# A change to a kernel

A Trainium2 kernel in raw Bass. Each change is traced through the code before it is run; then its result is given, and at the end why.

## The inputs

From the reference program:

~~~python
D_MODEL = 1024
BATCH = 1
SEQ = 1024
DEPTH = 1
HEAD_DIM = 64
CONV_WIDTH = D_MODEL // 2
CONV_K = 3
N_Q_HEADS = (D_MODEL // 2) // HEAD_DIM
N_KV_HEADS = 2
Q_PER_KV = N_Q_HEADS // N_KV_HEADS
ATTN_WIDTH = N_Q_HEADS * HEAD_DIM
KV_WIDTH = N_KV_HEADS * HEAD_DIM
MIX_WIDTH = CONV_WIDTH + ATTN_WIDTH
IN_WIDTH = 3 * CONV_WIDTH + ATTN_WIDTH + 2 * KV_WIDTH
WINDOW = 128
BLOCK = 128
N_BUCKETS = 32
MAX_DISTANCE = 128
N_EXPERTS = 32
TOP_K = 4
D_FF = D_MODEL
SWIGLU_LIMIT = 7.0
SWIGLU_ALPHA = 1.702
MOE_BLOCK = 128
EPS = 1e-5
kernel_name = "hymba_conv_swa_sink_t5_moe_block"
_drawn_inputs = setup_inputs
def setup_inputs(seed: int = 0) -> dict:
    key = jax.random.key(seed)
    ks = jax.random.split(key, 20)
    f32 = jnp.float32
    nrm = lambda k, shape, s: jax.random.normal(k, shape, f32) * s
    return {
        "x": nrm(ks[0], (BATCH, SEQ, D_MODEL), 1.0),
        "norm_mix": 1.0 + nrm(ks[1], (DEPTH, D_MODEL), 0.02),
        "w_in": nrm(ks[2], (DEPTH, D_MODEL, IN_WIDTH), D_MODEL ** -0.5),
        "b_in": nrm(ks[3], (DEPTH, IN_WIDTH), 0.02),
        "conv_w": nrm(ks[4], (DEPTH, CONV_K, CONV_WIDTH), CONV_K ** -0.5),
        "q_norm": 1.0 + nrm(ks[5], (DEPTH, HEAD_DIM), 0.02),
        "k_norm": 1.0 + nrm(ks[6], (DEPTH, HEAD_DIM), 0.02),
        "sinks": nrm(ks[7], (DEPTH, N_Q_HEADS), 1.0),
        "rel_bias": nrm(ks[8], (N_BUCKETS, N_Q_HEADS), 0.1),
        "out_norm_conv": 1.0 + nrm(ks[9], (DEPTH, CONV_WIDTH), 0.02),
        "out_norm_attn": 1.0 + nrm(ks[10], (DEPTH, ATTN_WIDTH), 0.02),
        "w_out": nrm(ks[11], (DEPTH, MIX_WIDTH, D_MODEL), MIX_WIDTH ** -0.5),
        "b_out": nrm(ks[12], (DEPTH, D_MODEL), 0.02),
        "norm_ffn": 1.0 + nrm(ks[13], (DEPTH, D_MODEL), 0.02),
        "w_router": nrm(ks[14], (DEPTH, D_MODEL, N_EXPERTS), D_MODEL ** -0.5),
        "b_router": nrm(ks[15], (DEPTH, N_EXPERTS), 0.01),
        "w1": nrm(ks[16], (DEPTH, N_EXPERTS, D_MODEL, 2 * D_FF), D_MODEL ** -0.5),
        "b1": nrm(ks[17], (DEPTH, N_EXPERTS, 2 * D_FF), 0.02),
        "w2": nrm(ks[18], (DEPTH, N_EXPERTS, D_FF, D_MODEL), D_FF ** -0.5),
        "b2": nrm(ks[19], (DEPTH, N_EXPERTS, D_MODEL), 0.02),
    }
def setup_inputs(seed=0):
    import zlib
    import numpy as np
    out = dict(_drawn_inputs(seed))
    spreads = {}
    factors = {'sinks': 5.325, 'b1': 6.852, 'b2': 7.921}
    for name, (base, spread) in spreads.items():
        noise = np.random.default_rng([zlib.crc32(name.encode()), seed]).standard_normal(out[name].shape)
        drawn = base * np.exp(spread * noise) if base else spread * noise
        out[name] = __import__('jax').numpy.asarray(drawn.astype(out[name].dtype))
    for name, factor in factors.items():
        out[name] = (out[name] * factor).astype(out[name].dtype)
    return out
~~~

## The kernel

This version passes the check below. Parts that the changes do not touch are left out, as marked.

~~~python
from contextlib import ExitStack
import numpy as np
import concourse.bass as bass
from concourse import mybir
ALU = mybir.AluOpType
ACT = mybir.ActivationFunctionType
F32 = mybir.dt.float32
BF16 = mybir.dt.bfloat16
I32 = mybir.dt.int32
U32 = mybir.dt.uint32
AX_X = mybir.AxisListType.X
P = 128
D = 1024
S = 1024
NB = S // P
KD = D // P
CW = 512
# ... lines 18 to 22 left out
AW = NH * HD
# ... lines 24 to 28 left out
NE = 32
TOP_K = 4
LIMIT = 7.0
ALPHA = 1.702
EPS = 1e-5
MASKED = -1e30
CAP = 256
SIZE_STEP = 8
SIZES = tuple(range(P, 209, SIZE_STEP)) + (CAP,)
TILE = 32
TILES = 3
SLIM = TILES * TILE
PIECES = 12
P1 = 8
LOADS = PIECES // 2
PW = 256
LW = 2 * PW
W1_LOADS = P1 // 2
Q = 32
RING = 6
REL_W = 384
C_ID, C_TRI, C_IOTA, C_ONES, C_E, C_PART, C_TOK, C_HOT = 0, 128, 256, 512, 640, 672, 673, 721
C_STACK = 689
# ... lines 52 to 77 left out
    def __init__(self, sem, unit=1, credit=0):
        self.sem, self.unit, self.credit = sem, unit, credit
# ... lines 80 to 83 left out
    def __init__(self, sem, per, credit=0):
        self.sem, self.per, self.credit, self.unit = sem, per, credit * per, 1
    def of(self, done_before, t):
        return done_before + (t + 1 + self.credit)
class Steps:
    def __init__(self, sem, per):
        self.sem, self.per, self.n = sem, per, 0
    def did(self, ins):
        ins.then_inc(self.sem, 1)
        self.n += 1
    def value(self, t):
        return t * self.per + self.n
# ... lines 96 to 101 left out
def mixer(nc, x_rows, out_rows, h2_rows, rel_rows, norm_mix, w_in, b_in, conv_w, q_norm, k_norm, sinks,
# ... lines 103 to 105 left out
    with ExitStack() as ctx:
        def sb(name, shape, dt=F32):
            return ctx.enter_context(nc.sbuf_tensor(name, shape, dt))
        def ps(name, shape):
            return ctx.enter_context(nc.psum_tensor(name, shape, F32))
        all_sems = []
        def sem(name):
            all_sems.append(ctx.enter_context(nc.semaphore(name)))
            return all_sems[-1]
        credited = []
        def event(name, unit=1, credit=0):
            e = Event(sem(name), unit, credit)
            if credit:
                credited.append(e)
            return e
# ... lines 121 to 310 left out
        def wait(eng, e, t):
            eng.wait_ge(e.sem, e.of(t))
        @block.sync
        def _(sp):
# ... lines 315 to 336 left out
            for i in range(2):
                first = CW + i * AW // 2
# ... lines 339 to 750 left out
        def _(pe):
# ... lines 752 to 778 left out
            def project_conv(t, c, parts=range(3)):
                pe.wait_ge(conv_w_loaded[c // 2], 48)
                for j in parts:
                    for k in range(KD):
                        first = j * CW + c * P
# ... lines 784 to 902 left out
def experts(nc, h2_rows, out_rows, w1, b1, w2, b2, cst, tri_b, ones_b, picked, gates, before, token, limits, marks):
# ... lines 904 to 913 left out
    with ExitStack() as ctx:
        def sb(name, shape, dt=F32):
            return ctx.enter_context(nc.sbuf_tensor(name, shape, dt))
        def ps(name, shape):
            return ctx.enter_context(nc.psum_tensor(name, shape, F32))
        def sem(name):
            return ctx.enter_context(nc.semaphore(name))
        credited = []
        def event(name, unit=1, credit=0):
            e = Event(sem(name), unit, credit)
            if credit:
                credited.append(e)
            return e
        def wait(eng, e, t):
            eng.wait_ge(e.sem, e.of(t))
        w_slot = sb("w_slot", [P, LOADS, KD, 2 * PW])
        b1T = sb("b1T", [P, 2 * P1, NE])
        b2T = sb("b2T", [P, KD, NE])
        b1_cur = sb("b1_cur", [P, 2 * P1])
        b2_cur = sb("b2_cur", [P, KD])
# ... lines 934 to 939 stand in the diff
        job_row = sb("job_row", [1, 2 * P], I32)
        jobs = sb("jobs", [1, 3], I32)
        iota_b = sb("iota_b", [P, CAP], BF16)
        place_cur = sb("place_cur", [P, NB])
        match = sb("match", [P, NB, CAP], BF16)
# ... lines 945 to 950 left out
        gate_cur = sb("gate_cur", [P, 2])
        idx_cur = sb("idx_cur", [P, 2], I32)
        x_got = sb("x_got", [P, 2, D])
        xT = sb("xT", [P, KD, CAP])
        glu = sb("glu", [P, 3, CAP])
        lin = sb("lin", [P, 3, CAP])
        sig = sb("sig", [P, 3, CAP])
        act_T = sb("act_T", [P, P1, CAP])
        act_rows = sb("act_rows", [P, 2 * PW])
        yT = sb("yT", [P, KD, CAP])
        b2_rows = yT[:].rearrange("p m n -> p (m n)")[:, 0:D]
        y_rows = sb("y_rows", [P, 2, D])
# ... lines 963 to 975 left out
        earlier = sb("earlier", [P, P])
        order = sb("order", [P, P], BF16)
        ends = sb("ends", [1, COLUMNS + WORDS], I32)
        ended, started, first, held, size, past, slim = (
# ... lines 980 to 984 left out
        ps_flat = [u[:].rearrange("p u n -> p (u n)") for u in ps_unit]
# ... lines 986 to 1001 left out
        rstep = Steps(sem("routing_step"), 0)
# ... lines 1003 to 1011 left out
        gathered_a = event("gathered_a", 16)
        gathered_b = event("gathered_b", 16)
# ... lines 1014 to 1018 left out
        unit_read = [event(f"unit_read{p}", 1, 1) for p in range(PIECES)]
        b1_ready = event("b1_ready")
        list_held = event("list_held")
        cur_ready = event("cur_ready")
# ... lines 1023 to 1035 left out
        hid_read = [event(f"hid_read{c}", 1, 1) for c in range(W1_LOADS)]
        out_read = [event(f"out_read{m}", 1, 1) for m in range(2)]
        min_ready = [event(f"min_ready{c}") for c in range(W1_LOADS)]
        sigmoid_ready = [event(f"sigmoid_ready{c}") for c in range(W1_LOADS)]
        gated_ready = [event(f"gated_ready{c}") for c in range(W1_LOADS)]
        rows_ready = [event(f"rows_ready{c}") for c in range(W1_LOADS)]
        actT_ready = [event(f"actT_ready{c}") for c in range(W1_LOADS)]
        def rounds(name, per, credit=0):
            e = Rounds(sem(name), per, credit)
            if credit:
# ... lines 1046 to 1057 stand in the diff
        slim_turned = rounds("slim_rows_turned", TILES)
# ... lines 1059 to 1065 stand in the diff
        TABLES = 6
        block = ctx.enter_context(nc.Block())
        def job_loop(eng):
            eng.wait_ge(experts_read, 1)
            eng.wait_ge(table_ready, TABLES)
            n = eng.value_load(jobs[0:1, 0:1], min_val=1, max_val=most_jobs)
            return eng.Fori(0, n)
        def job_counts(eng):
            eng.wait_ge(experts_read, 1)
            eng.wait_ge(table_ready, TABLES)
            wide = eng.value_load(ends[0:1, last_size - 1:last_size], min_val=0, max_val=most_jobs)
            slim_jobs = eng.value_load(jobs[0:1, 2:3], min_val=0, max_val=most_jobs)
            narrow_jobs = eng.value_load(jobs[0:1, 1:2], min_val=0, max_val=most_jobs)
            full = eng.value_load(ends[0:1, len(SIZES):COLUMNS], min_val=0, max_val=most_jobs)
            return wide, slim_jobs, narrow_jobs, full
        def wait_round(eng, e, jobs_done, t):
            eng.wait_ge(e.sem, e.of(jobs_done * e.per, t))
# ... lines 1083 to 1087 left out
        def expert_of(eng, q):
            return eng.value_load(job_row[0:1, bass.ds(q, 1)], min_val=0, max_val=NE - 1)
        def size_at(q):
            return job_row[0:1, bass.ds(q + P, 1)]
        def size_of(eng, q):
            return eng.value_load(size_at(q), min_val=0, max_val=last_size)
        @block.sync
        def _(sp):
            def load_pieces(i, e):
                w, first = (w1, 2 * i * PW) if 2 * i < P1 else (w2, (2 * i - P1) * PW)
                src = w[0, e, :, first:first + 2 * PW].rearrange("o (k p) f -> p (o k) f", p=P)
# ... lines 1099 to 1104 stand in the diff
                    e = expert_of(sp, q)
                    for i in range(LOADS):
                        wait(sp, w_used[i], q - 1)
                        load_pieces(i, bass.ds(e, 1))
            with sp.If(slim_jobs > 0):
                with sp.Fori(0, slim_jobs) as s:
                    q = s + wide
                    e = expert_of(sp, q)
                    for i in range(W1_LOADS):
# ... lines 1114 to 1131 stand in the diff
                    e = expert_of(sp, q)
                    for i in range(LOADS):
                        wait(sp, w_used[i], q - 1)
                        load_pieces(i, bass.ds(e, 1))
                        if i == W1_LOADS - 1:
                            wait(sp, hid_read[W1_LOADS - 1], t + slim_jobs - 1)
                            src = b1[0, bass.ds(e, 1), :].rearrange("o f -> (o f)")
                            sp.dma_start(b1_row[:], src.partition_broadcast(P)).then_inc(b1_loaded.sem, 16)
                    wait(sp, out_read[1], t + slim_jobs - 1)
                    src = b2[0, bass.ds(e, 1), :].rearrange("o f -> (o f)")
                    sp.dma_start(b2_row[:], src.partition_broadcast(P)).then_inc(b2_loaded.sem, 16)
        @block.gpsimd
        def _(pool):
            pool.dma_start(y_rows[0:NE, 0, :], b1[0, :, 0:D]).then_inc(pool_moved.sem, 16)
            pool.dma_start(y_rows[0:NE, 1, :], b1[0, :, D:2 * D]).then_inc(rows_moved.sem, 16)
            pool.dma_start(b2_rows[0:NE, :], b2[0]).then_inc(pool_moved.sem, 16)
            for e in credited:
                pool.sem_inc(e.sem, e.unit * e.credit)
            for e in credited_rounds:
# ... lines 1151 to 1156 left out
            def second_block(size, move):
                (small, a), (middle, b), (_, c) = second_rows
                with pool.If(size > small):
                    with pool.If(size > middle):
# ... lines 1161 to 1169 left out
            def get(done, i, n):
                nc.gpsimd.indirect_dma_start(
                    out=x_got[0:n, i, :], out_offset=None, in_=h2_rows,
                    in_offset=bass.IndirectOffsetOnAxis(ap=idx_next[0:n, i:i + 1], axis=0)).then_inc(done.sem, 16)
            def gather(t):
                get(gathered_a, 0, P)
                second_block(size_of(pool, t), lambda n: get(gathered_b, 1, n))
            def scatter(t):
                def put(i, n):
                    nc.gpsimd.indirect_dma_start(
                        out=out_rows, out_offset=bass.IndirectOffsetOnAxis(ap=idx_cur[0:n, i:i + 1], axis=0),
                        in_=y_rows[0:n, i, :], in_offset=None, compute_op=ALU.add).then_inc(pool_moved.sem, 16)
                put(0, P)
                second_block(size_of(pool, t), lambda n: put(1, n))
            pool.wait_ge(buffers, 1)
# ... lines 1185 to 1190 stand in the diff
                    wait(pool, xT_ready, q)
                    wait(pool, idx_ready, q + 1)
                    carry_wait(q, 0)
                    gather(q + 1)
                    wait(pool, pool_moved, q - 1)
# ... lines 1196 to 1198 left out
            with pool.If(slim_jobs > 0):
                with pool.Fori(0, slim_jobs) as s:
                    q = s + wide
# ... lines 1202 to 1204 left out
                    get(gathered_a, 0, P)
                    wait(pool, rows_moved, s - 1)
                    wait(pool, out_read[1], s)
                    carry_wait(q, 1)
                    nc.gpsimd.indirect_dma_start(
                        out=out_rows, out_offset=bass.IndirectOffsetOnAxis(ap=idx_cur[0:SLIM, 0:1], axis=0),
                        in_=y_rows[0:SLIM, 0, :], in_offset=None, compute_op=ALU.add).then_inc(rows_moved.sem, 16)
            with pool.If(narrow_jobs > 0):
                with pool.Fori(0, narrow_jobs) as t:
# ... lines 1214 to 1219 left out
                    wait(pool, out_read[1], t + slim_jobs)
                    carry_wait(q, 1)
                    nc.gpsimd.indirect_dma_start(
                        out=out_rows, out_offset=bass.IndirectOffsetOnAxis(ap=idx_cur[:, 0:1], axis=0),
                        in_=y_rows[:, 0, :], in_offset=None, compute_op=ALU.add).then_inc(rows_moved.sem, 16)
            pool.wait_ge(gathered_a.sem, 16)
            wait(pool, pool_moved, wide - 1)
            wait(pool, rows_moved, narrow_jobs + slim_jobs - 1)
        @block.scalar
        def _(act):
            nc.scalar.copy(gate_parts[:, :, 0, :], gates[:]).then_inc(parts_cast[0], 1)
            nc.scalar.copy(iota_b[:], cst[:, C_IOTA:C_IOTA + CAP]).then_inc(counters_copied, 1)
            act.wait_ge(parts_left[0], 1)
            nc.scalar.copy(gate_parts[:, :, 1, :], other[:]).then_inc(parts_cast[1], 1)
            nc.scalar.copy(entry[:, :, 0], cst[:, C_TOK:C_TOK + NB]).then_inc(counters_copied, 1)
            nc.scalar.copy(entry[:, :, 1], cst[:, C_TOK + NB:C_TOK + 2 * NB]).then_inc(counters_copied, 1)
            for bank in ps_flat:
                nc.scalar.activation(bank, cst[:, 0:2 * CAP], ACT.Copy, scale=0.0).then_inc(units_cleared, 1)
# ... lines 1238 to 1243 left out
            nc.scalar.activation(b1_units[:, :, 1, :], turned[:, :, 1, :], ACT.Identity,
                                 bias=cst[:, C_ONES:C_ONES + 1]).then_inc(biases_read, 1)
# ... lines 1246 to 1251 left out
            def wide_job(q):
                e = expert_of(act, q)
                wait(act, unit_read[PIECES - 1], q - 1)
                nc.scalar.copy(b2_cur[:], b2T[:, :, bass.ds(e, 1)].rearrange("p m o -> p (m o)")).then_inc(b2_ready.sem, 1)
                for p in range(P1):
                    wait(act, glu_ready[p], q)
                    nc.scalar.activation(sig[:, p % 3, :], glu[:, p % 3, :], ACT.Sigmoid,
                                         scale=ALPHA).then_inc(sig_ready[p].sem, 1)
                wait(act, b2_ready, q)
                for p in range(P1, PIECES):
# ... lines 1262 to 1266 left out
                    last.then_inc(unit_read[p].sem, 1)
# ... lines 1268 to 1271 left out
            def narrow_job(t, q):
                for c in range(W1_LOADS):
                    wait(act, min_ready[c], t)
                    nc.scalar.activation(sig[:, c % 2, :], glu[:, c % 2, :], ACT.Sigmoid,
                                         scale=ALPHA).then_inc(sigmoid_ready[c].sem, 1)
                wait(act, last_turned, t)
                nc.scalar.copy(act_T[:, KD - 2:KD, 0:P], ps_act[:, 0:2, :]).then_inc(actT_ready[W1_LOADS - 1].sem, 1)
                wait(act, b2_loaded, t)
                wait(act, cur_ready, q)
                nc.scalar.activation(b2_row[:], b2_row[:], ACT.Copy, scale=gate_cur[:, 0:1]).then_inc(b2_gated.sem, 1)
            wide, slim_jobs, narrow_jobs, full = job_counts(act)
            with act.If(wide > 0):
                with act.Fori(0, wide) as q:
                    wide_job(q)
            def slim_sigmoid(s, t):
                wait_round(act, slim_min, s, t)
                nc.scalar.activation(sig[:, t, :], glu[:, t, :], ACT.Sigmoid, scale=ALPHA).then_inc(slim_sig.sem, 1)
            def slim_read_act(s, t):
                wait_round(act, slim_turned, s, t)
                nc.scalar.copy(act_T[:].rearrange("p (g r) n -> p r g n", r=2)[:, :, :, t * TILE:(t + 1) * TILE],
                               ps_act[:, 0:2, :].rearrange("p r (g n) -> p r g n", g=W1_LOADS)).then_inc(slim_actT.sem, 1)
            def slim_read_out(s, q, t):
                if t < TILES - 1:
# ... lines 1295 to 1297 left out
                for g in range(W1_LOADS):
                    last = nc.scalar.copy(y_rows[t * TILE:(t + 1) * TILE, 0, g * PW:(g + 1) * PW],
                                          ps_flat[TILES + t][g * TILE:(g + 1) * TILE, 0:PW])
                last.then_inc(slim_out_read.sem, 1)
            with act.If(slim_jobs > 0):
                with act.Fori(0, slim_jobs) as s:
                    q = s + wide
                    slim_sigmoid(s, 0)
                    slim_sigmoid(s, 1)
# ... lines 1307 to 1316 stand in the diff
                    slim_read_out(s, q, 2)
            with act.If(narrow_jobs > 0):
                with act.Fori(0, narrow_jobs) as t:
                    narrow_job(t, t + full)
        @block.vector
        def _(dve):
            v = nc.vector
            def then_wait(ins):
                rstep.did(ins)
                dve.wait_ge(rstep.sem, rstep.n)
            def match_tokens(t, e, base):
                v.tensor_scalar(place_cur[:], place[:, :, e].rearrange("p b o -> p (b o)"),
                                base, None, ALU.subtract).then_inc(place_taken.sem, 1)
# ... lines 1330 to 1343 left out
            v.tensor_tensor(other[:], gates[:], gate_parts[:, :, 0, :], ALU.subtract).then_inc(parts_left[0], 1)
# ... lines 1345 to 1360 left out
            then_wait(v.tensor_scalar(first[:], started[:], job, -float(CAP), ALU.subtract, ALU.mult))
            then_wait(v.scalar_tensor_tensor(out=junk_e[:, 2, :], in0=cst[:, C_E:C_E + NE], scalar=ended[:], in1=counts[:],
                                             op0=ALU.is_equal, op1=ALU.mult, accum_out=held[:]))
            then_wait(v.tensor_scalar(past[:], ended[:], NE - 0.5, 4096.0, ALU.is_gt, ALU.mult))
            then_wait(v.scalar_tensor_tensor(out=limits[:, 1, :], in0=limits[:, 0, :], scalar=first[:],
                                             in1=held[:].broadcast_to([P, last_size]), op0=ALU.add, op1=ALU.is_lt,
                                             accum_out=size[:]))
            then_wait(v.scalar_tensor_tensor(out=slim[:], in0=first[:], scalar=float(SLIM), in1=held[:], op0=ALU.add,
# ... lines 1369 to 1377 left out
            v.tensor_copy(fields[:, 2:3], first[:]).then_inc(fields_cast, 1)
            dve.wait_ge(parts_cast[1], 1)
            v.tensor_tensor(gates[:], other[:], gate_parts[:, :, 1, :], ALU.subtract).then_inc(parts_left[1], 1)
            dve.wait_ge(parts_left[1], 1)
            then_wait(v.tensor_tensor(other[:], counts[:].unsqueeze(1).broadcast_to([P, NB, NE]), rank[:], ALU.subtract))
            then_wait(v.tensor_tensor(other[:], other[:], token[:].unsqueeze(2).broadcast_to([P, NB, NE]), ALU.add))
# ... lines 1384 to 1387 left out
            v.tensor_tensor(jobs[0:1, 1:2], last_job[0:1, NE - 1:NE],
                            ps_list[0:1, 3 * P + len(SIZES):3 * P + COLUMNS], ALU.subtract).then_inc(table_ready, 1)
            v.tensor_copy(other_jobs[:], ps_list[0:1, 3 * P + last_size - 1:3 * P + last_size]).then_inc(others_read, 1)
            dve.wait_ge(others_read, 1)
            v.tensor_tensor(jobs[0:1, 2:3], ps_list[0:1, 3 * P + len(SIZES):3 * P + COLUMNS], other_jobs[:],
                            ALU.subtract).then_inc(table_ready, 1)
            v.tensor_scalar(order[:], cst[:, C_IOTA:C_IOTA + P], order_rank[:], None, ALU.is_equal).then_inc(order_ready, 1)
            v.tensor_copy(jobs[0:1, 0:1], last_job[0:1, NE - 1:NE]).then_inc(table_ready, 1)
            then_wait(v.tensor_tensor(rank[:], rank[:], other[:], ALU.subtract))
# ... lines 1397 to 1408 left out
            def clip(q, p, n):
# ... lines 1410 to 1412 left out
                v.tensor_scalar(lin[:, p % 3, 0:n], ps_unit[p % RING][:, 1, 0:n], b1_cur[:, 2 * p + 1:2 * p + 2], LIMIT + 1.0,
                                ALU.add, ALU.min).then_inc(unit_read[p].sem, 1)
# ... lines 1415 to 1439 left out
            def wide_job(q, squares):
                e = expert_of(dve, q)
                e_next = expert_of(dve, q + 2)
                v.tensor_copy(b1_cur[:], b1T[:, :, bass.ds(e, 1)].rearrange("p m o -> p (m o)")).then_inc(b1_ready.sem, 1)
# ... lines 1444 to 1457 left out
                v.tensor_copy(gate_cur[:], gate_held[:]).then_inc(cur_ready.sem, 1)
                wait(dve, gathered_a, q + 1)
                wait(dve, gathered_b, q + 1)
# ... lines 1461 to 1463 left out
            def match_narrow(t, e, base):
                v.tensor_scalar(place_cur[:], place[:, :, e].rearrange("p b o -> p (b o)"),
                                base, None, ALU.subtract).then_inc(place_taken.sem, 1)
# ... lines 1467 to 1471 left out
            def read_narrow_list(t):
                wait(dve, listed, t)
                v.tensor_copy(list_sb[:, 0, :], ps_list[:, 0:5]).then_inc(list_read.sem, 1)
                wait(dve, list_read, t)
                v.scalar_tensor_tensor(out=idx_next[:, 0:1], in0=list_sb[:, 0, 0:1], scalar=32.0, in1=list_sb[:, 0, 1:2],
                                       op0=ALU.mult, op1=ALU.add).then_inc(idx_ready.sem, 1)
                v.tensor_reduce(gate_next[:, 0:1], list_sb[:, 0, 2:5], AX_X, ALU.add).then_inc(gate_summed.sem, 1)
            def clip_rows(t, q, c):
# ... lines 1480 to 1482 left out
                v.tensor_tensor(hid[:, c % 2, :], ps_hid[c], b1_row[:, c * LW:(c + 1) * LW],
                                ALU.add).then_inc(hid_read[c].sem, 1)
                wait(dve, hid_read[c], t if c < W1_LOADS - 1 else t + slim_jobs)
                pairs = hid[:, c % 2, :].rearrange("p (f u) -> p f u", u=2)
                v.tensor_scalar(glu[:, c % 2, :], pairs[:, :, 0], LIMIT, None, ALU.min).then_inc(min_ready[c].sem, 1)
# ... lines 1488 to 1503 left out
            def narrow_job(t, q):
                e_next = expert_of(dve, q + 2)
                for c in range(W1_LOADS):
# ... lines 1507 to 1510 left out
                    if c == 1:
                        wait(dve, gate_summed, q)
                        wait(dve, pool_moved, wide - 1)
                        wait(dve, rows_moved, t + slim_jobs - 1)
                        v.tensor_copy(idx_cur[:, 0:1], idx_next[:, 0:1])
                        v.tensor_copy(gate_cur[:, 0:1], gate_next[:, 0:1]).then_inc(cur_ready.sem, 1)
                        wait(dve, cur_ready, q)
                        read_narrow_list(q + 1)
                wait(dve, gathered_a, q + 1)
                turn_x(q + 1, P // Q)
                wait(dve, b2_gated, t)
                for m in range(2):
                    cols = slice(m * LW, (m + 1) * LW)
                    wait(dve, w_used[W1_LOADS + m], q)
                    v.scalar_tensor_tensor(out=y_rows[:, 0, cols], in0=ps_out[m], scalar=gate_cur[:, 0:1],
                                           in1=b2_row[:, cols], op0=ALU.mult, op1=ALU.add).then_inc(out_read[m].sem, 1)
                match_narrow(q + 2, bass.ds(e_next, 1), base_row[:, bass.ds(q + 2, 1)])
            wide, slim_jobs, narrow_jobs, full = job_counts(dve)
            most_wide = dve.value_load(ends[0:1, last_size - 1 - small:last_size - small], min_val=0, max_val=most_jobs)
            with dve.If(most_wide > 0):
                with dve.Fori(0, most_wide) as q:
                    wide_job(q, CAP // Q)
            with dve.If(most_wide < wide):
# ... lines 1534 to 1557 stand in the diff
                if t == 2:
                    wait_round(dve, slim_turned, s, 0)
# ... lines 1560 to 1568 stand in the diff
                    wait(dve, list_held, q)
                    for t in range(TILES):
                        slim_clip_round(s, q, t)
                        if t == 0:
                            read_narrow_list(q + 1)
                        slim_finish_round(s, t)
                    wait(dve, pool_moved, wide - 1)
                    wait(dve, rows_moved, s - 1)
                    v.tensor_copy(idx_cur[:, 0:1], idx_held[:, 0:1])
                    v.tensor_copy(gate_cur[:, 0:1], gate_held[:, 0:1]).then_inc(cur_ready.sem, 1)
# ... lines 1579 to 1588 stand in the diff
        @block.tensor
        def _(pe):
            def list_tokens(t):
                wait(pe, matched, t)
                for h in range(2):
# ... lines 1594 to 1603 left out
            def piece(q, p, n):
# ... lines 1605 to 1608 left out
                first = p % 2 * PW
                wait(pe, unit_read[(p + RING) % PIECES], q - 1 if p < RING else q)
                for u in range(2):
                    for k in range(KD):
# ... lines 1613 to 1631 left out
            def first_layer(t, q, c):
# ... lines 1633 to 1635 left out
                wait(pe, unit_read[RING + c], wide - 1)
                if c < TILES - 1:
                    wait_round(pe, round_read, slim_jobs - 1, c)
                elif c < TILES:
                    wait(pe, hid_read[W1_LOADS - 1], slim_jobs - 1)
                else:
                    wait_round(pe, slim_out_read, slim_jobs - 1, c - TILES)
                wait(pe, hid_read[c], t - 1 if c < W1_LOADS - 1 else t + slim_jobs - 1)
# ... lines 1644 to 1646 left out
            def second_layer(t, q, m, ks):
                for k in ks:
                    if k == 0:
                        wait(pe, w_loaded[W1_LOADS + m], q)
                        wait(pe, unit_read[RING + W1_LOADS + m], wide - 1)
                        wait_round(pe, slim_out_read, slim_jobs - 1, W1_LOADS + m - TILES)
                        wait(pe, out_read[m], t - 1 if m == 0 else t + slim_jobs - 1)
# ... lines 1654 to 1659 left out
            def turn_last(t):
                wait(pe, rows_ready[W1_LOADS - 1], t)
                first = (W1_LOADS - 1) % 2 * PW
# ... lines 1663 to 1701 left out
            def biases():
                pe.wait_ge(pool_moved.sem, 32)
                pe.wait_ge(rows_moved.sem, 16)
                for m in range(2 * P1):
                    first = (m // 2) * PW + m % 2
# ... lines 1707 to 1736 left out
            pe.wait_ge(units_cleared, RING)
# ... lines 1738 to 1747 left out
            narrow_jobs = pe.value_load(jobs[0:1, 1:2], min_val=0, max_val=most_jobs)
            reached_jobs = [pe.snap((words[i // DIGITS] >> BITS * (i % DIGITS)) & ((1 << BITS) - 1)) for i in range(last_size)]
            wide, hint = 0, None
            for i in range(last_size):
                next_is_there = None
                if i + 1 < last_size:
                    next_is_there = pe.to_reg(pe.snap(reached_jobs[i] < reached_jobs[i + 1]))
                hint = run_size(last_size - i, wide, reached_jobs[i], hint, next_is_there)
                wide = reached_jobs[i]
            def slim_first(t, k):
                i, f = k // 2, k % 2
# ... lines 1759 to 1770 stand in the diff
                    if t == 0 and f == 0:
                        wait(pe, w_loaded[i], q)
# ... lines 1773 to 1779 stand in the diff
                    last.then_inc(slim_out.sem, 1)
            def slim_turn(s, t):
                wait_round(pe, slim_rows, s, t)
                for r in range(2):
                    first = t % 2 * PW + r * P
# ... lines 1785 to 1801 stand in the diff
                    if k == 3:
                        list_rows(q + 1)
                wait(pe, w_loaded[W1_LOADS - 1], q)
                for t in range(TILES):
                    for k in (KD - 2, KD - 1):
                        last = slim_first(t, k)
                    last.then_inc(round_done.sem if t < TILES - 1 else w_used[W1_LOADS - 1].sem, 1)
                slim_turn(s, 0)
                slim_second(s, q, 0, range(0, 4))
                slim_turn(s, 1)
                slim_second(s, q, 0, range(4, KD))
                slim_second(s, q, 1, range(0, 4))
                slim_turn(s, 2)
                slim_second(s, q, 1, range(4, KD))
                slim_second(s, q, 2, range(0, KD))
            with pe.If(slim_jobs > 0):
                with pe.If(wide < 1):
                    first_rows()
                with pe.Fori(0, slim_jobs) as s:
                    slim_job(s, s + wide)
            full = wide + slim_jobs
            with pe.If(narrow_jobs > 0):
                with pe.If(full < 1):
                    first_rows()
                with pe.Fori(0, narrow_jobs) as t:
                    narrow_job(t, t + full)
def program(nc, x, norm_mix, w_in, b_in, conv_w, q_norm, k_norm, sinks, rel_bias, out_norm_conv,
            out_norm_attn, w_out, b_out, norm_ffn, w_router, b_router, w1, b1, w2, b2, const, out):
    x_rows = x.rearrange("o s d -> (o s) d")
    out_rows = out.rearrange("o s d -> (o s) d")
    h2_rows = nc.dram_tensor("h2_rows", (S, D), F32, kind="Internal").ap()
    rel_rows = nc.dram_tensor("rel_rows", (NH, REL_W), F32, kind="Internal").ap()
    with ExitStack() as ctx:
        cst = ctx.enter_context(nc.sbuf_tensor("cst", [P, C_HOT], F32))
# ... lines 1836 to 1839 left out
        before = ctx.enter_context(nc.sbuf_tensor("before", [P, NB + 1, NE], BF16))
# ... lines 1841 to 1867 left out
~~~

## The check

Each version is built for the chip and then run in the instruction-level simulator with its race detector on. The run must end, and the outputs must be finite and agree with the reference within bounds. A version can fail by a data race, a semaphore race, a deadlock, NaN or inf, wrong values, a read of memory that it has not written, or a refusal by the build. The simulator fills memory that was never written with NaN and refuses most reads of bytes that still belong to an earlier tile.

## Change 1, to the kernel above

~~~diff
--- before.py
+++ after.py
@@ -934,6 +934,9 @@
         b1_row = sb("b1_row", [P, 2 * D])
         b2_row = sb("b2_row", [P, D])
         hid = sb("hid", [P, 2, LW])
+        b_stage = sb("b_stage", [SLIM, 3 * D])
+        b_parts = sb("b_parts", [P, 3 * D], BF16)
+        hot_b = sb("hot_b", [P, TILE], BF16)
         place = sb("place", [P, NB, NE])
         gate_parts = sb("gate_parts", [P, NB, 3, NE], BF16)
         base_row = sb("base_row", [P, P])
@@ -1046,12 +1049,12 @@
                 credited_rounds.append(e)
             return e
         credited_rounds = []
-        b1_spread = event("b1_spread", 64)
-        b2_spread = event("b2_spread", 16)
+        b_staged = sem("biases_staged")
+        b_split = Steps(sem("biases_split"), 0)
+        hot_ready = event("slim_expert_marked")
         round_done = rounds("round_done", TILES - 1)
         round_read = rounds("round_read", TILES - 1, 1)
         slim_min = rounds("slim_min_ready", TILES)
-        slim_clip = rounds("slim_clip_ready", TILES)
         slim_sig = rounds("slim_sigmoid_ready", TILES)
         slim_gated = rounds("slim_gated", TILES)
         slim_rows = rounds("slim_rows_ready", TILES)
@@ -1059,7 +1062,6 @@
         slim_actT = rounds("slim_actT_ready", TILES)
         slim_out = rounds("slim_out_done", TILES - 1)
         slim_out_read = rounds("slim_out_read", TILES, 1)
-        slim_b2 = event("slim_b2_gated")
         pool_moved = Event(sem("pool_moved"), 32, 1)
         rows_moved = Event(sem("rows_moved"), 16, 1)
         carried = [event(f"carried{i}", 1, 1) for i in range(2)]
@@ -1099,6 +1101,9 @@
                 sp.dma_start(w_slot[:, i, :, :], src).then_inc(w_loaded[i].sem, 16)
             sp.wait_ge(pool_moved.sem, 32)
             sp.wait_ge(rows_moved.sem, 16)
+            for i in range(TILES):
+                sp.dma_start(b_stage[i * NE:(i + 1) * NE, 0:2 * D], b1[0]).then_inc(b_staged, 16)
+                sp.dma_start(b_stage[i * NE:(i + 1) * NE, 2 * D:], b2[0]).then_inc(b_staged, 16)
             wide, slim_jobs, narrow_jobs, full = job_counts(sp)
             with sp.If(wide > 0):
                 with sp.Fori(0, wide) as q:
@@ -1114,18 +1119,11 @@
                         wait(sp, w_used[i], q - 1)
                         src = w1[0, bass.ds(e, 1), 2 * i * P:2 * (i + 1) * P, :].rearrange("o (k p) f -> p (o k) f", p=P)
                         sp.dma_start(w_slot[:, i, :, :].rearrange("p (k c) f -> p k (c f)", k=2), src).then_inc(w_loaded[i].sem, 16)
-                    wait(sp, hid_read[W1_LOADS - 1], s - 1)
-                    for g in range(W1_LOADS):
-                        src = b1[0, bass.ds(e, 1), g * LW:(g + 1) * LW].rearrange("o f -> (o f)")
-                        sp.dma_start(b1_row[g * TILE:(g + 1) * TILE, 0:LW], src.partition_broadcast(TILE)).then_inc(b1_spread.sem, 16)
                     for i in range(2):
                         wait(sp, w_used[W1_LOADS + i], q - 1)
                         src = w2[0, bass.ds(e, 1), 4 * i * P:4 * (i + 1) * P, :].rearrange("o (k p) f -> p (o k) f", p=P)
                         sp.dma_start(w_slot[:, W1_LOADS + i, :, :].rearrange("p (k c) f -> p k (c f)", k=4),
                                      src).then_inc(w_loaded[W1_LOADS + i].sem, 16)
-                    wait(sp, out_read[1], s - 1)
-                    src = b2[0, bass.ds(e, 1), :].rearrange("o f -> (o f)")
-                    sp.dma_start(b2_row[0:SLIM, :], src.partition_broadcast(SLIM)).then_inc(b2_spread.sem, 16)
             with sp.If(narrow_jobs > 0):
                 with sp.Fori(0, narrow_jobs) as t:
                     q = t + full
@@ -1185,6 +1183,19 @@
             wait(pool, idx_ready, 0)
             get(gathered_a, 0, P)
             get(gathered_b, 1, P)
+            def split_step(ins):
+                b_split.did(ins)
+                pool.wait_ge(b_split.sem, b_split.n)
+            split_step(nc.gpsimd.memset(b_parts[:], 0.0))
+            split_step(nc.gpsimd.memset(hot_b[:], 0.0))
+            pool.wait_ge(b_staged, 16 * 2 * TILES)
+            whole, middle, low = slice(0, SLIM), slice(NE, 2 * NE), slice(2 * NE, SLIM)
+            split_step(nc.gpsimd.tensor_copy(b_parts[whole, :], b_stage[whole, :]))
+            split_step(nc.gpsimd.tensor_tensor(b_stage[whole, :], b_stage[whole, :], b_parts[whole, :], ALU.subtract))
+            split_step(nc.gpsimd.tensor_copy(b_parts[middle, :], b_stage[middle, :]))
+            split_step(nc.gpsimd.tensor_copy(b_parts[low, :], b_stage[low, :]))
+            split_step(nc.gpsimd.tensor_tensor(b_stage[low, :], b_stage[low, :], b_parts[low, :], ALU.subtract))
+            split_step(nc.gpsimd.tensor_copy(b_parts[low, :], b_stage[low, :]))
             wide, slim_jobs, narrow_jobs, full = job_counts(pool)
             with pool.If(wide > 0):
                 with pool.Fori(0, wide) as q:
@@ -1307,10 +1318,6 @@
                     slim_read_act(s, 0)
                     slim_sigmoid(s, 2)
                     slim_read_act(s, 1)
-                    wait(act, b2_spread, s)
-                    wait(act, cur_ready, q)
-                    nc.scalar.activation(b2_row[0:SLIM, :], b2_row[0:SLIM, :], ACT.Copy,
-                                         scale=gate_cur[0:SLIM, 0:1]).then_inc(slim_b2.sem, 1)
                     slim_read_act(s, 2)
                     slim_read_out(s, q, 0)
                     slim_read_out(s, q, 1)
@@ -1534,24 +1541,19 @@
                 with dve.Fori(most_wide, wide) as q:
                     wide_job(q, P // Q + 1)
             def slim_clip_round(s, q, t):
-                if t == 0:
-                    wait(dve, b1_spread, s)
                 if t < TILES - 1:
                     wait_round(dve, round_done, s, t)
                 else:
                     wait(dve, w_used[W1_LOADS - 1], q)
-                last = v.tensor_tensor(hid[:, t % 2, :], ps_flat[t], b1_row[:, 0:LW], ALU.add)
+                pairs = ps_flat[t].rearrange("p (f u) -> p f u", u=2)
+                v.tensor_scalar(glu[:, t, :], pairs[:, :, 0], LIMIT, None, ALU.min).then_inc(slim_min.sem, 1)
+                v.tensor_scalar(lin[:, t, :], pairs[:, :, 1], LIMIT, -LIMIT, ALU.min,
+                                ALU.max).then_inc(round_read.sem if t < TILES - 1 else hid_read[W1_LOADS - 1].sem, 1)
+            def slim_finish_round(s, t):
                 if t < TILES - 1:
-                    last.then_inc(round_read.sem, 1)
                     wait_round(dve, round_read, s, t)
                 else:
-                    last.then_inc(hid_read[W1_LOADS - 1].sem, 1)
                     wait(dve, hid_read[W1_LOADS - 1], s)
-                pairs = hid[:, t % 2, :].rearrange("p (f u) -> p f u", u=2)
-                v.tensor_scalar(glu[:, t, :], pairs[:, :, 0], LIMIT, None, ALU.min).then_inc(slim_min.sem, 1)
-                v.tensor_scalar(lin[:, t, :], pairs[:, :, 1], LIMIT, -LIMIT, ALU.min, ALU.max).then_inc(slim_clip.sem, 1)
-            def slim_finish_round(s, t):
-                wait_round(dve, slim_clip, s, t)
                 wait_round(dve, slim_sig, s, t)
                 v.tensor_tensor(sig[:, t, :], sig[:, t, :], glu[:, t, :], ALU.mult).then_inc(slim_gated.sem, 1)
                 wait_round(dve, slim_gated, s, t)
@@ -1560,9 +1562,12 @@
                 v.scalar_tensor_tensor(out=act_rows[:, t % 2 * PW:(t % 2 + 1) * PW], in0=lin[:, t, :], scalar=1.0,
                                        in1=sig[:, t, :], op0=ALU.add, op1=ALU.mult).then_inc(slim_rows.sem, 1)
             with dve.If(slim_jobs > 0):
+                dve.wait_ge(b_split.sem, b_split.n)
                 with dve.Fori(0, slim_jobs) as s:
                     q = s + wide
+                    e = expert_of(dve, q)
                     e_next = expert_of(dve, q + 2)
+                    v.tensor_copy(hot_b[0:SLIM, :], cst[0:SLIM, bass.ds(e + C_STACK, 1)].broadcast_to([SLIM, TILE])).then_inc(hot_ready.sem, 1)
                     wait(dve, gate_summed, q)
                     v.tensor_copy(idx_held[:, 0:1], idx_next[:, 0:1])
                     v.tensor_copy(gate_held[:, 0:1], gate_next[:, 0:1]).then_inc(list_held.sem, 1)
@@ -1579,10 +1584,9 @@
                     wait(dve, gathered_a, q + 1)
                     turn_x(q + 1, P // Q)
                     match_narrow(q + 2, bass.ds(e_next, 1), base_row[:, bass.ds(q + 2, 1)])
-                    wait(dve, slim_b2, s)
                     wait_round(dve, slim_out_read, s, TILES - 1)
-                    v.scalar_tensor_tensor(out=y_rows[0:SLIM, 0, :], in0=y_rows[0:SLIM, 0, :], scalar=gate_cur[0:SLIM, 0:1],
-                                           in1=b2_row[0:SLIM, :], op0=ALU.mult, op1=ALU.add).then_inc(out_read[1].sem, 1)
+                    v.tensor_scalar(y_rows[0:SLIM, 0, :], y_rows[0:SLIM, 0, :], gate_cur[0:SLIM, 0:1], None,
+                                    ALU.mult).then_inc(out_read[1].sem, 1)
             with dve.If(narrow_jobs > 0):
                 with dve.Fori(0, narrow_jobs) as t:
                     narrow_job(t, t + full)
@@ -1759,12 +1763,17 @@
                 for g in range(W1_LOADS):
                     w = w_slot[:, i, :, :].rearrange("p (k c) f -> p k (c f)", k=2)[:, f, g * LW:(g + 1) * LW]
                     last = pe.matmul(ps_flat[t][g * TILE:(g + 1) * TILE, :], xT[:, k, t * TILE:(t + 1) * TILE], w,
-                                     start=(k == 0), stop=(k == KD - 1), tile_position=(0, g * TILE))
+                                     start=False, stop=(k == KD - 1), tile_position=(0, g * TILE))
                 return last
+            def slim_bias(t, bank, first, n):
+                for g in range(W1_LOADS):
+                    pe.matmul(bank[g * TILE:(g + 1) * TILE, 0:n], hot_b[:], b_parts[:, first + g * n:first + (g + 1) * n],
+                              start=True, stop=False, tile_position=(0, g * TILE))
             def slim_second(s, q, t, ks):
                 if ks[0] == 0:
                     wait(pe, unit_read[RING + TILES + t], wide - 1)
                     wait_round(pe, slim_out_read, s - 1, t)
+                    slim_bias(t, ps_flat[TILES + t], 2 * D, PW)
                     wait_round(pe, slim_actT, s, t)
                 for k in ks:
                     i, f = W1_LOADS + k // 4, k % 4
@@ -1773,7 +1782,7 @@
                     for g in range(W1_LOADS):
                         w = w_slot[:, i, :, :].rearrange("p (k c) f -> p k (c f)", k=4)[:, f, g * PW:(g + 1) * PW]
                         last = pe.matmul(ps_flat[TILES + t][g * TILE:(g + 1) * TILE, 0:PW], act_T[:, k, t * TILE:(t + 1) * TILE], w,
-                                         start=(k == 0), stop=(k == KD - 1), tile_position=(0, g * TILE))
+                                         start=False, stop=(k == KD - 1), tile_position=(0, g * TILE))
                     if t == TILES - 1 and f == 3:
                         last.then_inc(w_used[i].sem, 1)
                 if t < TILES - 1 and ks[-1] == KD - 1:
@@ -1785,17 +1794,19 @@
                     last = pe.transpose(ps_act[:, r, :], act_rows[:, first:first + P], ident)
                 last.then_inc(slim_turned.sem, 1)
             def slim_job(s, q):
+                wait(pe, hot_ready, s)
+                for t in range(TILES):
+                    wait(pe, unit_read[RING + t], wide - 1)
+                    if t < TILES - 1:
+                        wait_round(pe, round_read, s - 1, t)
+                    else:
+                        wait(pe, hid_read[W1_LOADS - 1], s - 1)
+                    slim_bias(t, ps_flat[t], 0, LW)
                 wait(pe, xT_ready, q)
                 for k in range(KD - 2):
                     if k % 2 == 0:
                         wait(pe, w_loaded[k // 2], q)
                     for t in range(TILES):
-                        if k == 0:
-                            wait(pe, unit_read[RING + t], wide - 1)
-                            if t < TILES - 1:
-                                wait_round(pe, round_read, s - 1, t)
-                            else:
-                                wait(pe, hid_read[W1_LOADS - 1], s - 1)
                         last = slim_first(t, k)
                     if k % 2 == 1:
                         last.then_inc(w_used[k // 2].sem, 1)
~~~

### Trace

1. Hunks in order.
   - Buffers: b_stage [96, 3072] fp32, b_parts [128, 3072] bf16 and hot_b [128, 32] bf16 are added.
   - Semaphores: b1_spread, b2_spread, slim_clip and slim_b2 go; b_staged, b_split and hot_ready come.
   - sync: six bias DMAs before the loops. The per-job loads of b1_row and b2_row go, with waits on hid_read[3] and out_read[1].
   - gpsimd: two memsets, then a three-way bf16 split.
   - scalar: the b2 gating goes, with waits on b2_spread and cur_ready.
   - vector: clips read PSUM directly; hot_b is written per job; the final gating loses slim_b2 and b2_row.
   - tensor: slim_bias opens banks 0..2 and 3..5 with start=True; the weight matmuls become start=False; bank waits move to the head of slim_job.

2. Space: growth is 12288 + 6144 + 64 = 18496 bytes per partition. The printed tensors come to about 183,000 bytes before it, so about 201,500 after, against roughly 208 KiB. Several tensors are left out, so no exact total can be formed.

3. Staging: three copies of b1 [32, 2048] and b2 [32, 1024] fill rows 0..95. Six DMAs give 96, and `pool.wait_ge(b_staged, 16 * 2 * TILES)` asks for 96, so only full completion of all six meets it. Every split step waits on its own count, 1 to 8. That is the wait which the Trainium skill's GPSIMD page asks for between Pool instructions where the later one reads partitions that a different core wrote in the one before.

4. Split values: rows 0..31 keep hi. After the subtraction all rows of b_stage hold b-hi. Rows 32..63 get mid. Rows 64..95 get mid, subtract it, then hold low. A column of three ones therefore sums hi+mid+low. Rows 96..127 of both operands are zero by the memsets. The hot column is cst column e+689, and 689+32 = 721 = C_HOT, in bounds. The contents of that constant are left out.

5. Who orders hot_b and b_parts? The vector engine waits for b_split.n = 8, fixed when the earlier gpsimd block was traced, and then increments hot_ready. The tensor engine waits for hot_ready at s+1. Rewriting hot_b in job s+1 follows the vector wait on slim_out_read(s, 2), which follows the last second-layer matmul, hence every slim_bias of job s. Ordered.

6. PSUM bits: for band g, slim_bias writes partitions 32g..32g+31, all 512 columns in the first layer and 256 in the second, with start=True. That clears and sets only its own quadrant, and the later start=False matmuls add there. Bias columns g*512 of b1 and 2D+g*256 of b2 match the removed loads. The new gating, (out+b2)*gate, equals the old expression.

7. Bank reuse: round_read now rides on the lin clip, while the glu clip also reads the bank. Can bias for s+1 overwrite a bank that glu still reads? slim_finish_round waits slim_sig, which scalar posts after slim_min, so glu is complete before hot_ready(s+1). For s=0 the unit_read waits still precede the write, and hot_ready(0) is later in the vector stream than the wide jobs. No hole here.

8. gate_cur on the vector engine: slim_b2 used to carry cur_ready back before the final gating. Now the write is followed by turn_x, match_narrow and waits, then the read as a scalar. Per the Trainium skill's VectorE page, even one intervening vector instruction removes the stale scalar read. match_narrow also increments place_taken after the write; its following lines are left out. This is a weak suspicion at most.

9. The other job of the removed scalar wait: `wait(act, cur_ready, q)`. cur_ready(q) is incremented by the gate_cur copy, after `wait(dve, rows_moved, s - 1)` and `wait(dve, pool_moved, wide - 1)`. In the old order scalar passed it before any slim_read_out, so its copies into `y_rows[t * TILE:(t + 1) * TILE, 0, ...]` came after the previous scatter had finished reading y_rows. What orders them now?
   - The scalar stream is slim_sigmoid, slim_read_act and slim_read_out, with waits on slim_min, slim_turned and whatever slim_read_out holds. In that function three lines are left out after `if t < TILES - 1:`. A wait on slim_out, an else and a wait on w_used with q would fill exactly those three; they cannot be confirmed.

10. Follow s=1, t=0. The scatter of job 0 is issued by gpsimd after out_read[1] of job 0. The vector engine posts that increment, then goes to job 1: hot_b, hot_ready, clips, finish rounds. Its wait for rows_moved(0) stands after the whole `for t in range(TILES)` loop.
    - Tensor work for job 1 needs hot_ready(1), xT_ready, w_loaded, slim_rows, slim_actT and slim_out_read(0, ...). None is posted after the completion of scatter 0.
    - gathered_a(q+1), which the vector engine awaited in job 0, was issued before scatter 0.
    - slim_rows(1, 2) is posted before the vector wait on rows_moved(0).
    So slim_out(1, 0) can be reached and scalar can write rows 0..31 of y_rows while the DMA still reads rows 0..95. The sync waits on out_read show only vector completion, not DMA completion.

11. At s=0 the same gap faces the last wide scatter: its pool_moved(wide-1) is awaited by the vector engine after its rounds, and scalar no longer hears of it through cur_ready. The other removed waits protected only b1_row, b2_row and hid, which slim jobs no longer touch.

12. Deadlock: hot_ready(s) needs job s-1 finished on the tensor and scalar engines, and neither needs hot_ready(s) for that. The gpsimd split waits only on sync DMAs whose own waits are met by the opening loads. No cycle.

13. Weighing: arithmetic, PSUM bits and the new buffers hold on the printed lines. The removed wait on cur_ready was the only printed path from the scatter's completion to scalar's y_rows writes. A race on y_rows between scalar and the earlier scatter DMA is forecast, at the first or second slim job. The residual doubt is the three unprinted lines of slim_read_out.

Verdict before the run: it fails with a data race (chance of passing: 17 in 100).

### Result

The version failed with a data race.

~~~text
RaceCondition: Serialization hazard (Pool instruction with Q7 core 2 reading SBUF partitions 32-47 then Pool instruction with Q7 core 0 reading SBUF partitions 32-47): the earlier instruction completes at semaphore $245 >= 16 and engine Pool has only waited for $245 >= 0 when the current instruction issues; two Q7 cores both reading, or both writing, the same 16 SBUF partitions at the same time can corrupt data and hang the Pool engine (seen on trn2 hardware). Make the Pool engine wait for the earlier instruction's completion before it issues the current one.
Earlier instruction:
I-1784 :  PL DMACopy out=[dt.float32@x_got_set:[[2048, 128], [1, 1024]]] in=[dt.float32@h2_rows_set:[[1024, 1024], [1, 1024]], dt.int32@idx_next_set:[[2, 128], [1, 1]], R[Pool_last_index_1782]] queue=qPoolDynamic mode=Copy oob_is_err=True cce_op=AluOpType.bypass single_packet=False ant_dge_precooked=False  update:S[gathered_a]+=16
Current instruction:
I-1797 :  PL TensorCopy wait:S[biases_split]>=4 out=[dt.bfloat16@b_parts_set+98304:[[3072, 32], [1, 3072]]] in=[dt.float32@b_stage_set+98304:[[3072, 32], [1, 3072]]]  update:S[biases_split]++1
~~~

## Trying a fix

The message names two Pool instructions. The earlier, I-1784, is `get(gathered_a, 0, P)`: it reads `idx_next` on partitions 0 to 127, so core 2 serves partitions 32-47. The later, I-1797, is the `middle` copy, whose operand starts at partition 32, so core 0 serves 32-47. The change added this copy after the gather, and its waits count only `b_split`, at 4 here; nothing waits for $245, `gathered_a`, to reach 16. Step 3 ordered the split steps among themselves only. A repair has to await both opening gathers, since `gathered_b` reads `idx_next` too, before the shifted slices; the `low` steps from partition 64 are then covered. Steps 9 to 11 found a second missing order, on `y_rows`: scalar needs its `cur_ready` wait back before `slim_read_out`. That wait also carries the `gate_cur` write of step 8 back to vector through `slim_out_read`.

~~~diff
--- before.py
+++ after.py
@@ -1189,4 +1189,6 @@
             split_step(nc.gpsimd.memset(b_parts[:], 0.0))
             split_step(nc.gpsimd.memset(hot_b[:], 0.0))
+            pool.wait_ge(gathered_a.sem, 16)
+            pool.wait_ge(gathered_b.sem, 16)
             pool.wait_ge(b_staged, 16 * 2 * TILES)
             whole, middle, low = slice(0, SLIM), slice(NE, 2 * NE), slice(2 * NE, SLIM)
@@ -1320,4 +1322,5 @@
                     slim_read_act(s, 1)
                     slim_read_act(s, 2)
+                    wait(act, cur_ready, q)
                     slim_read_out(s, q, 0)
                     slim_read_out(s, q, 1)
~~~

Both gathers are complete before any copy whose start partition is shifted, and neither gather waits for the split, so no cycle arises. The scalar wait is met once vector finishes its three rounds, which need nothing from `slim_read_out`; it orders the `y_rows` copies after the previous scatter. No space is added. The risks left are the unprinted contents of the constant at `C_STACK` and any further hazard behind the first message; they weigh less than the closed paths. Chance of passing: 80 in 100.

The patched version passed the check.

The run confirms that the patched version passes; it was not run on a chip. The gather waits cure the reported fault. They stand earlier than the `middle` copy needs, so the gathers no longer overlap the `whole` steps; the memsets still may. The scalar wait was not tested alone, and the try states its `y_rows` order as found although that rests on left-out lines of `slim_read_out`, so its need is not proven.

## Why change 1 failed

The deciding rule is that two Q7 cores may not both read, or both write, the same 16 partitions unordered. It comes from the message. The Trainium skill's GPSIMD page supports its basis: consecutive Pool instructions are no barrier between cores. Before the change, these split steps did not exist, so this copy with its shifted start did not follow the opening gathers. A chip is exposed too: corruption or a Pool hang is possible on trn2.

The trace in hindsight. The forecast of a data race was right, but for another cause than the reported one: steps 9 to 11 blamed scalar's `y_rows` writes against a scatter. Step 3 decided the miss: it checked the split steps against each other, but not against the two gathers issued just before them on Pool.

Step 13 is false in "the new buffers hold on the printed lines", since the read of `b_stage` collides, and in "at the first or second slim job": the failure comes in the fifth split step, before any job. Step 11 is false in "protected only b1_row, b2_row and hid": the removed wait on `slim_clip` guarded `lin`, which the `round_read` and `hid_read` waits now cover, and `slim_b2` carried `cur_ready` for `gate_cur`, as step 8 itself says.

The `y_rows` race was not shown by a run: the failing run stopped before the slim jobs, and step 9 rested on three left-out lines of `slim_read_out`.

To carry over. When Pool instructions whose operands start at different partitions follow each other, Pool-issued indirect DMAs included, map each instruction's Q7 cores from its own start partition. Where two different cores would both read, or both write, the same 16 partitions, check that Pool waits for the earlier instruction's completion before it issues the later one.
